# A change to a kernel

A Trainium2 kernel in raw Bass. Each change is traced through the code before it is run; then its result is given, and at the end why.

## The inputs

From the reference program:

~~~python
D_MODEL = 1024
BATCH = 1
SEQ = 256
DEPTH = 1
D_MIX = D_MODEL
HEAD_DIM = 64
RET_WIDTH = D_MIX // 2
SB_WIDTH = D_MIX - RET_WIDTH
N_RET_HEADS = RET_WIDTH // HEAD_DIM
N_SB_HEADS = SB_WIDTH // HEAD_DIM
RET_CHUNK = 128
SB_BLOCK = 128
ROPE_BASE = 10000.0
IN_COLS = 4 * RET_WIDTH + 3 * SB_WIDTH
N_KEYS = 128
N_EXPERTS = N_KEYS * N_KEYS
PEER_HEADS = 8
PEER_TOPK = 16
PEER_QDIM = 256
PEER_HALF = PEER_QDIM // 2
PEER_BLOCK = 128
EPS = 1e-6
N_ATTN_HEADS = 8
N_KV_GROUPS = 2
HEADS_PER_GROUP = N_ATTN_HEADS // N_KV_GROUPS
ATTN_WIDTH = N_ATTN_HEADS * HEAD_DIM
CONV_WIDTH = D_MODEL - ATTN_WIDTH
KV_WIDTH = N_KV_GROUPS * HEAD_DIM
N_BRANCH = 3
CMP_BLOCK = 32
CMP_STRIDE = 16
CMP_HIDDEN = 4 * HEAD_DIM
SEL_BLOCK = 64
SEL_TOPK = 16
WINDOW = 512
Q_BLOCK = 128
CONV_K = 3
D_FF = 4 * D_MODEL
IN_WIDTH = ATTN_WIDTH + 6 * KV_WIDTH + N_BRANCH * N_ATTN_HEADS + 3 * CONV_WIDTH
NEG = -1e30
FORCE_BONUS = 1e4
_drawn_inputs = setup_inputs
def setup_inputs(seed=0):
    out = dict(first_inputs(seed))
    for name, value in second_inputs(seed + 1).items():
        if name != "x":
            out[name + "_2"] = value
    return out
def setup_inputs(seed=0):
    import zlib
    import numpy as np
    out = dict(_drawn_inputs(seed))
    spreads = {}
    factors = {'g_mix_norm_2': 3.368,
     'g_q_2': 8.0,
     'g_k_2': 8.0,
     'b_cmp1_2': 8.0,
     'b_cmp2_2': 38.911,
     'g_out_2': 4.856,
     'g_ffn_norm_2': 4.425}
    for name, (base, spread) in spreads.items():
        noise = np.random.default_rng([zlib.crc32(name.encode()), seed]).standard_normal(out[name].shape)
        drawn = base * np.exp(spread * noise) if base else spread * noise
        out[name] = __import__('jax').numpy.asarray(drawn.astype(out[name].dtype))
    for name, factor in factors.items():
        out[name] = (out[name] * factor).astype(out[name].dtype)
    return out
~~~

## The kernel

This version passes the check below. Parts that the changes do not touch are left out, as marked.

~~~python
import itertools
from contextlib import ExitStack
import numpy as np
import concourse.bass as bass
from concourse import mybir
ALU = mybir.AluOpType
ACT = mybir.ActivationFunctionType
AX = mybir.AxisListType
F32 = mybir.dt.float32
F32R = mybir.dt.float32r
U32 = mybir.dt.uint32
I32 = mybir.dt.int32
P = 128
NB = 2
T = NB * P
D = 1024
KC = D // P
HD = 64
NH = 8
HW = NH * HD
CHUNK = 512
SLOT = KC * CHUNK
PARTS = 4
PART = SLOT // PARTS
RING = 2
# ... lines 26 to 28 left out
NKEY = 128
# ... lines 30 to 40 left out
NCMP = 15
CMPW = 32
CSTEP = 16
NPAIR = CMPW // 2
CF = 256
NG = 2
R = NH // NG
ZW = 2840
DFF = 4096
Z_Q, Z_KC, Z_VC, Z_KS, Z_VS, Z_KW, Z_VW, Z_G, Z_H, Z_C, Z_B = (
    0, 512, 640, 768, 896, 1024, 1152, 1280, 1304, 1816, 2328)
PAIRS = [(0, 0), (0, 1), (1, 1)]
# ... lines 53 to 58 left out
CONST = {}
def constants():
    i = np.arange(P)
    parts = {
# ... lines 63 to 67 left out
    dist = np.empty((P, NB, T))
# ... lines 69 to 79 left out
    parts["freq"] = np.tile(np.float32(10000.0) ** (-np.arange(half, dtype=np.float32) / np.float32(half)), (P, 1))
    parts["iota"] = np.tile(np.arange(NKEY), (P, 1))
    at, out = 0, []
# ... lines 83 to 105 left out
M_SHIFT, M_SCALE, M_SHIFT2, M_SCALE2 = 0, KC, 3 * KC, 4 * KC
G_1, G_2, G_MIX, G_OUT, G_FFN = range(5)
STREAM = (
# ... lines 109 to 133 stand in the diff
    def __call__(self, ins):
        self.n += 1
# ... lines 136 to 140 left out
def two_blocks(nc, a, out, stop=None):
    ctx = ExitStack()
    with ctx:
        def sb(name, shape, dt=F32):
            return ctx.enter_context(nc.sbuf_tensor(name, shape, dt))
        def sem(name):
            return ctx.enter_context(nc.semaphore(name))
# ... lines 148 to 150 left out
        h_tok = sb("h_tok", [P, NB, D])
# ... lines 152 to 168 left out
        st = sb("st", [P, 10, 16])
        cbias = sb("cbias", [P, 2, 2])
        w2 = sb("w2", [P, 2, 2, HD])
        b2 = sb("b2", [1, 2, HD])
        besti = sb("besti", [P, NB, 2, PH, PK], U32)
        gatec = sb("gatec", [P, NB, NH, 3])
        mx = sb("mx", [P, 2, NB, R])
        sm = sb("sm", [P, 2, NB, R])
        kcn = sb("kcn", [64, 2, HD])
        kcq = sb("kcq", [64, HD])
        kcst = sb("kcst", [64, 4])
        kcmpT = sb("kcmpT", [P, 64])
# ... lines 181 to 186 left out
        ps = ctx.enter_context(nc.psum_tensor("ps", [P, 8, 512], F32))
        psf = ps[:, :, :].rearrange("p b n -> p (b n)")
# ... lines 189 to 192 left out
        ident, ones = con("ident"), con("ones")
# ... lines 194 to 236 left out
        qT2 = arena[:, o:o + 1024].rearrange("p (c t) -> p c t", c=4)
        kT2 = arena[:, o + 1024:o + 2048].rearrange("p (r g t) -> p r g t", r=2, g=NG)
        kvA = arena[:, o + 2048:o + 3072].rearrange("p (v g t) -> p v g t", v=2, g=NG)
        blkT = arena[:, o + 3072:o + 4032].rearrange("p (v m c) -> p v m c", v=2, m=NPAIR)
        hdnT = arena[:, o + 4032:o + 4160].rearrange("p (f c) -> p f c", f=2)
        o += 4288
        ptile = arena[:, o:o + 3072].rearrange("p (k n) -> p k n", k=2)
        pT = arena[:, o + 3072:o + 4608].rearrange("p (k r t) -> p k r t", k=3, r=R)
        kdup = arena[:, o:o + 1024].rearrange("p (b r g u d) -> p b r g u d", b=NB, r=2, g=NG, u=2)
        o += 4608
        tmp = arena[:, o:o + 1024].rearrange("p (b n) -> p b n", b=NB)
        hdn_raw = arena[0:2 * NCMP, o:o + 2 * CF]
# ... lines 249 to 253 left out
        sh1 = h_tok[:, :, HW:D]
        sh2 = GATE2.rearrange("p (b n) -> p b n", b=NB)
        convw = late[:, 0:3 * HW].rearrange("p (k n) -> p k n", k=3)
        vbd = spare[:, 0:512].rearrange("p (g r d) -> p g r d", g=NG, r=R)
        pcmp = spare[:, 512:1024].rearrange("p (b h n) -> p b h n", b=NB, h=NH)
        pcT = spare[:, 1024:1536].rearrange("p (b g t) -> p b g t", b=NB, g=NG)
# ... lines 260 to 268 left out
        w_used = sem("w_used")
# ... lines 270 to 272 left out
        emptied_by = {"act": sem("emptied_by_act"), "dve": sem("emptied_by_dve")}
# ... lines 274 to 281 left out
        S = {n: sem(n) for n in names}
# ... lines 283 to 285 left out
        acts_landed = [sem(f"acts_landed{k}") for k in range(AHEAD)]
        block = ctx.enter_context(nc.Block())
# ... lines 288 to 294 stand in the diff
            first = j < ADA_FIRST
            if first:
# ... lines 297 to 305 left out
        def stands(eng, kind, j):
            n = NTH[kind, j]
            if kind in RAW:
                eng.wait_ge(w_used, RAW_BEFORE[n + 1])
            else:
                eng.wait_ge(parts_used, SPLIT_BEFORE[n + 1])
        def slot_left(eng, n):
            if STREAM[n][0] in RAW:
                eng.wait_ge(w_used, RAW_BEFORE[n + 1])
            else:
                eng.wait_ge(split_lo, SPLIT_BEFORE[n + 1])
        def part_of(kind, raw, u, cols=CHUNK):
            if kind in ("wq", "up"):
                return raw.rearrange("p (k n) -> p k n", n=CHUNK)[:, :, u * P:(u + 1) * P]
            part = raw[:, u * PART:(u + 1) * PART]
            return part.rearrange("p (k n) -> p k n", n=CHUNK)[:, :, 0:cols]
        def split_part(kind, v, u, cols=CHUNK):
# ... lines 323 to 330 stand in the diff
            return lambda k: gains[:, which, k:k + 1]
        def width(kind, j):
            return min(CHUNK, ZW - j * CHUNK) if kind == "win2" else CHUNK
        @block.sync
        def _(sp):
# ... lines 336 to 341 left out
            def weights(n):
                kind, j, _ = STREAM[n]
                slot = wring[:, n % RING, :]
# ... lines 345 to 358 left out
                else:
                    w = a[{"win": "w_in", "wout": "w_out", "wq": "w_query", "win2": "w_in2",
                           "wo": "w_o", "up": "w_up"}[kind]]
                    last = min((j + 1) * CHUNK, w.shape[1])
# ... lines 363 to 397 left out
            for u in range(2):
                sp.wait_ge(gates_stored[u], 16 * (T // 32))
# ... lines 400 to 405 left out
            for j in range(2, STEPS):
                weights(NTH["ex", j])
                if j + 2 >= AHEAD and j + 2 < STEPS:
                    sp.wait_ge(S["a_lo_ready"], (j + 3 - AHEAD) * PARTS)
# ... lines 410 to 417 left out
            sp.dma_start(late[:, 0:3 * HW], a["conv_w"].partition_broadcast(P)).then_inc(ld_late, 16)
# ... lines 419 to 425 left out
        def _(pe):
            def slot(n, inner):
# ... lines 428 to 438 stand in the diff
                    at = bank * 512 + GROUPS * j + g
                    mm = pe.matmul(psf[:, at:at + 1], sum_place[j][:, g * P:(g + 1) * P], ones[:, 0:1],
# ... lines 441 to 455 left out
            def split_landed(n, u):
                pe.wait_ge(split_lo, SPLIT_BEFORE[n] + u + 1)
            def token_part(kind, u, bank, cols):
                hi, lo = (split_part(kind, v, u, cols) for v in (w_hi, w_lo))
                for kk in range(2):
                    k = 2 * u + kk
                    for b in range(NB):
                        t = slice(b * P, (b + 1) * P)
                        o = ps[:, bank + b, 0:cols]
                        pe.matmul(o, hT_hi[:, k, t], hi[:, kk, :], start=(k == 0), stop=False)
                        pe.matmul(o, hT_hi[:, k, t], lo[:, kk, :], start=False, stop=False)
                        mm = pe.matmul(o, hT_lo[:, k, t], hi[:, kk, :], start=False, stop=(k == KC - 1))
                mm.then_inc(parts_used, 1)
            def column_part(bank, u):
                hi, lo = (v[:, u, :].rearrange("p (k n) -> p k n", n=P) for v in (w_hi, w_lo))
# ... lines 471 to 476 left out
            def row_part(u, first, last):
                hi, lo = (v[:, u, :].rearrange("p (s n) -> p s n", n=512) for v in (w_hi, w_lo))
# ... lines 479 to 486 left out
            def by_tokens(kind, j, rounds=None, parts=range(PARTS)):
                n = NTH[kind, j]
                bank = free_banks(n)
                for u in parts:
                    if rounds and u % 2 == 0:
# ... lines 492 to 497 stand in the diff
                for u in range(PARTS):
                    split_landed(n, u)
                    column_part(bank, u)
# ... lines 501 to 506 left out
            def turn_h(count, src, scale=lambda b, k: b):
                for b in range(NB):
                    pe.wait_ge(S["h_ready"], count - 1 + b)
# ... lines 510 to 518 left out
            def copied(r):
                pe.wait_ge(S["tr_copied_act"], r)
                pe.wait_ge(S["tr_copied_dve"], r)
            def head_scores(bank, b4):
                for n, (jb, ib) in enumerate(PAIRS):
                    for c in range(4):
                        lo = HD * b4
# ... lines 526 to 528 left out
            def head_values(bank, tile, v, b4):
                for hh in range(4):
                    col = (2 * hh + b4) * HD
# ... lines 532 to 645 left out
            for j in range(TURN_AFTER + 1, STEPS):
                n = NTH["dn", j]
                bank = free_banks(n)
# ... lines 649 to 654 left out
            pe.wait_ge(S["spread_out"], T // TT)
            for j in range(STEPS):
                for u in range(PARTS):
                    pe.wait_ge(S["a_lo_ready"], j * PARTS + u + 1)
# ... lines 659 to 666 stand in the diff
                    for b in range(NB):
                        at = 4 * 512 + (v * NG + g) * T + b * P
# ... lines 669 to 771 stand in the diff
                by_tokens("wo", j, 5 if j == 0 else None)
            turn_x(10)
            for half in range(2):
                h_stands(6, half)
            last = DFF // CHUNK - 1
            for j in range(last + 2):
                if j <= last:
                    by_columns("up", j)
                if j >= 1:
                    for u in range(PARTS):
                        pe.wait_ge(S["a_lo_ready"], (STEPS + j - 1) * PARTS + u + 1)
# ... lines 783 to 785 left out
        def _(act):
            own = Chain(act, act_own)
            def squares(b0, width, view, row):
                for b in range(NB):
                    act.activation(view(b)[1], view(b)[0], ACT.Square,
                                   accum_out=st[:, row, b0 + b:b0 + b + 1]).then_inc(S["sumsq"], 1)
            def add_squares(j, wait, count, junk):
                act.wait_ge(S[wait], count)
                cols = slice(j * CHUNK, (j + 1) * CHUNK)
                for b in range(NB):
                    act.activation(junk[:, b, 0:CHUNK], x_tok[:, b, cols], ACT.Square,
                                   accum_out=st[:, 0, NB * j + b:NB * j + b + 1]).then_inc(S["sumsq"], 1)
            def root(cols, src, dst, wait, count, done):
                act.wait_ge(S[wait], count)
# ... lines 800 to 803 left out
            def split(kind, j, acts=None, last=None, parts=range(PARTS)):
                n = NTH[kind, j]
                act.wait_ge(w_in_slot[n % RING], 16 * (n // RING + 1))
                for u in parts:
                    if acts is not None:
                        if last is not None:
                            act.wait_ge(parts_used, SPLIT_BEFORE[last] + u + 1)
                        act.copy(a_hi[:, u, :], acts[:, u, :]).then_inc(S["a_hi_ready"], 1)
                    if SPLIT_BEFORE[n]:
                        act.wait_ge(parts_used, SPLIT_BEFORE[n] + u + 1 - PARTS)
                    act.copy(split_part(kind, w_hi, u, width(kind, j)),
                             part_of(kind, wring[:, n % RING, :], u, width(kind, j))).then_inc(split_hi, 1)
# ... lines 816 to 918 left out
            def take_spread(turn):
# ... lines 920 to 925 left out
                act.copy(spread[u][:, :, e * TT:(e + 1) * TT],
                         psf[:, at:at + TT * NKEY].rearrange("p (t n) -> p n t", n=NKEY)).then_inc(S["spread_out"], 1)
# ... lines 928 to 931 left out
            for j in range(STEPS):
# ... lines 933 to 950 left out
                if j + 1 == TURN_AFTER - 2:
                    act.wait_ge(S["score_max"], NB)
                    act.activation(sel[:, :, 2, :], sel[:, :, 2, :], ACT.Exp).then_inc(S["exp_done"], 1)
# ... lines 954 to 958 left out
            for b in range(NB):
                act.wait_ge(S["x2_ready"], b + 1)
                act.activation(ptile[:, b, 0:D], x_tok[:, b, :], ACT.Square, accum_out=st[:, 0, b:b + 1])\
                    .then_inc(S["sumsq"], 1)
            root(NB, 1, 2, "var", 3, "std")
            h_round(4, gain=gain(G_MIX))
# ... lines 965 to 995 stand in the diff
                        src = src.unsqueeze(2).to_broadcast([P, NG, R, NCMP])
# ... lines 997 to 1039 stand in the diff
            h_round(5, gain=gain(G_OUT))
            split("wo", 1)
            for j in range(2):
# ... lines 1043 to 1047 left out
            for j in range(DFF // CHUNK + 1):
# ... lines 1049 to 1053 left out
                if j < DFF // CHUNK:
                    b0 = pair("up", j)
                    if j >= 2:
                        act.wait_ge(S["a_lo_ready"], (STEPS + j - 1) * PARTS)
# ... lines 1058 to 1060 left out
        def _(pool):
# ... lines 1062 to 1072 left out
            pool.wait_ge(emptied_by["act"], emptied_count("win", R_K))
            for b in range(NB):
# ... lines 1075 to 1082 left out
                pool.tensor_tensor(dst[:, :, 1, :], dst[:, :, 1, :], rot[1], ALU.add).then_inc(S["rot_ready"], 1)
# ... lines 1084 to 1088 left out
            pool.wait_ge(emptied_by["act"], emptied_count("win2", 4))
            u = z[:, :, Z_H:Z_H + HW]
            pool.tensor_tensor(u, z[:, :, Z_C:Z_C + HW], u, ALU.mult).then_inc(S["u_ready"], 1)
            pool.wait_ge(S["u_ready"], 1)
            for k, v in ((1, sh1), (2, sh2)):
                pool.dma_start(v[k:P, :, :], u[0:P - k, :, :]).then_inc(S["u_shifted"], 16)
# ... lines 1095 to 1101 stand in the diff
            own(pool.tensor_tensor(sh1, sh1, tap(1), ALU.mult))
# ... lines 1103 to 1108 stand in the diff
            own = Chain(dve, dve_own)
            def rstd(turn, n, width):
                dve.tensor_scalar(st[:, 1, 0:n], st[:, 0, 0:n], 1.0 / width, EPS, ALU.mult, ALU.add)\
# ... lines 1112 to 1114 left out
            def copy_round(r, dst):
                dve.wait_ge(S["tr_done"], r)
                dve.tensor_copy(dst, psf[:, 6 * 512:8 * 512]).then_inc(S["tr_copied_dve"], 1)
            def split(kind, j, acts=None, step=None, parts=range(PARTS)):
                n = NTH[kind, j]
                for u in parts:
                    if acts is not None:
                        act_rest(acts, u, step)
                    dve.wait_ge(split_hi, SPLIT_BEFORE[n] + u + 1)
                    hi, lo = (split_part(kind, v, u, width(kind, j)) for v in (w_hi, w_lo))
                    dve.tensor_tensor(lo, part_of(kind, wring[:, n % RING, :], u, width(kind, j)), hi, ALU.subtract)\
                        .then_inc(split_lo, 1)
# ... lines 1127 to 1425 left out
            dve.sem_inc(S["late_free"], 1)
            for n in range(next(placed), SPLIT_BEFORE[NTH["ex", 0]]):
                split("dn", STEPS - 1 - (SPLIT_BEFORE[NTH["ex", 0]] - 1 - n) // PARTS, parts=[n % PARTS])
            def weigh(j):
                act_j = acts_in[j % AHEAD].rearrange("p f (g t) -> p f g t", t=16)
                gates = gates_in[:, j // 2 % 2, :, (j % 2) * EF:(j % 2 + 1) * EF, :].rearrange("p g f t -> p f g t")
                dve.wait_ge(acts_landed[j % AHEAD], 16 * (j // AHEAD + 1))
                dve.wait_ge(gates_landed[j // 2 % 2], 16 * (j // 4 + 1))
                dve.tensor_tensor(act_j, act_j, gates, ALU.mult).then_inc(S["weighed"], 1)
            def act_rest(source, u, step):
                dve.wait_ge(S["a_hi_ready"], step * PARTS + (u + 1))
# ... lines 1437 to 1445 left out
            for b in range(NB):
                own(dve.tensor_tensor(h_tok[:, b, :], psf[:, 1024 * (2 + b):1024 * (3 + b)], GATE2, ALU.mult))
                dve.tensor_tensor(x_tok[:, b, :], x_tok[:, b, :], h_tok[:, b, :], ALU.add).then_inc(S["x2_ready"], 1)
            scales(3, NB, D, 8)
# ... lines 1450 to 1456 stand in the diff
            head_sums(4, zq, sqq)
            def key_sums(r):
# ... lines 1459 to 1472 stand in the diff
                for hi in range(2):
                    win = kvA[:, v, :, :].rearrange("p g (n m two) -> p two m g n", two=2, m=8)
                    code = peT[:, v, 8 * hi:8 * hi + 8].unsqueeze(2).unsqueeze(2).to_broadcast([P, 8, NG, NCMP])
# ... lines 1476 to 1486 stand in the diff
            dve.tensor_tensor(zq, zq, head_gain(3), ALU.mult)
            for r in range(2):
                spread_r = st[:, 9, 4 * r:4 * r + 4].rearrange("p (b g) -> p b g", b=NB)
                own(dve.tensor_tensor(zk[r], zk[r], spread_r.unsqueeze(3).to_broadcast([P, NB, NG, HD]), ALU.mult))
                for b in range(NB):
                    ins = dve.tensor_tensor(kdup[:, b, r, :, :, :],
                                            zk[r][:, b, :, :].unsqueeze(2).to_broadcast([P, NG, 2, HD]),
                                            small[:, 5 + r, :].unsqueeze(1).unsqueeze(1).to_broadcast([P, NG, 2, HD]),
# ... lines 1495 to 1518 stand in the diff
                    return dve.tensor_tensor(dst, src, c, ALU.mult)
                t = tmp[:, :, 0:coef.shape[2] * HD].rearrange("p b (h d) -> p b h d", d=HD)
                own(dve.tensor_tensor(t, src, c, ALU.mult))
                return dve.tensor_tensor(dst, dst, t, ALU.add)
            oh = heads(h_tok[:, :, 0:HW])
# ... lines 1524 to 1540 stand in the diff
                dve.wait_ge(S["kstd"], 1)
                own(dve.reciprocal(kcst[:, 3:4], kcst[:, 2:3]))
                own(dve.scalar_tensor_tensor(kcn[:, 0, :], kcn[:, 0, :], kcst[:, 3:4], small[0:64, 4, :],
                                             ALU.mult, ALU.mult))
                dve.tensor_copy(kcn[:, 1, :], kcn[:, 0, :]).then_inc(S["kcn_ready"], 1)
            def by_head(v):
                return v.rearrange("p (b h) n -> p b h n", b=NB)
            def compressed_scores():
                dve.wait_ge(S["cs_done"], 1)
# ... lines 1550 to 1556 stand in the diff
                own(dve.tensor_reduce(cst[:, 0, :], pcs, AX.X, ALU.max))
                dve.tensor_tensor(pcs, pcs, cst[:, 0, :].unsqueeze(2).to_broadcast([P, NB * NH, CSTEP]),
                                  ALU.subtract).then_inc(S["c_max"], 1)
            def compressed_weights():
                lo, hi = CONST["cmask"]
                mask = const[:, lo:hi].rearrange("p (b n) -> p b n", b=NB)
                dve.wait_ge(S["c_exp"], 1)
                dst = pcmp[:, :, :, 0:CSTEP]
                dve.tensor_tensor(dst, by_head(pcs), mask.unsqueeze(2).to_broadcast([P, NB, NH, CSTEP]), ALU.mult)\
                    .then_inc(S["c_ready"], 1)
                dve.wait_ge(S["c_ready"], 1)
                total, coef = (cst[:, k, :].rearrange("p (b h) -> p b h", b=NB) for k in (1, 2))
                own(dve.tensor_reduce(total, dst, AX.X, ALU.add))
                own(dve.tensor_scalar(total, total, 1e-30, None, ALU.max))
# ... lines 1571 to 1591 stand in the diff
            split("wo", 1)
            for j in range(2):
# ... lines 1594 to 1598 left out
                dve.sem_inc(emptied_by["dve"], 1)
                dve.sem_inc(S["x1_ready"], 1)
# ... lines 1601 to 1603 left out
            for j in range(DFF // CHUNK + 1):
# ... lines 1605 to 1608 left out
                if j < DFF // CHUNK:
                    t = uT[:, j % 2, :, :].rearrange("p f t -> p (f t)")
                    dve.wait_ge(emptied_by["act"], emptied_count("up", j))
# ... lines 1612 to 1665 left out
~~~

## The check

Each version is built for the chip and then run in the instruction-level simulator with its race detector on. The run must end, and the outputs must be finite and agree with the reference within bounds. A version can fail by a data race, a semaphore race, a deadlock, NaN or inf, wrong values, a read of memory that it has not written, or a refusal by the build. The simulator fills memory that was never written with NaN and refuses most reads of bytes that still belong to an earlier tile. The race detector takes semaphore waits and drains, with what follows from them, as order. Queue order serves between TensorE's matmuls and transposes, except in the row-tile case below; on another engine it does not order a compute instruction's write after an earlier compute instruction's read, whatever the distance. It also counts as data races, when nothing orders them, two engines on one PSUM bank and 32-partition quadrant, reads included; two matmuls from different row tiles of one tiling mode into one bank and quadrant; and two Pool instructions in which different Q7 cores both read or both write the same 16 partitions, the cores being counted from each operand's start partition. A wait on an engine's compute instruction covers its earlier compute instructions. Most reads of SBUF or PSUM bytes last written under another tensor's name are refused, padding included.

## Change 1, to the kernel above

~~~diff
--- before.py
+++ after.py
@@ -109,25 +109,31 @@
     [("win", j, "act") for j in WIN] + [("wout", j, "dve") for j in range(2)]
     + [("wq", j, "act") for j in range(4)] + [("dn", j, "act") for j in range(STEPS)]
     + [("ex", j, None) for j in range(STEPS)]
-    + [("win2", j, "act") for j in range(6)] + [("cmp", j, None) for j in range(2)]
+    + [("win2", j, "act") for j in range(4)] + [("cmp", j, None) for j in range(2)]
+    + [("win2", j, "act") for j in range(4, 6)]
     + [("wo", j, "dve") for j in range(2)]
     + [("up", 0, "act")]
     + [x for j in range(1, 8) for x in (("up", j, "act"), ("down", j - 1, None))] + [("down", 7, None)]
 )
 NTH = {(k, j): n for n, (k, j, _) in enumerate(STREAM)}
 def emptied():
-    found, count, place = {}, {"act": 0, "dve": 0}, 0
-    for n, (_, _, who) in enumerate(STREAM):
+    found, count, last = {}, {"act": 0, "dve": 0}, {0: None, 1: None}
+    pair = 0
+    for n, (kind, j, who) in enumerate(STREAM):
         if who:
             count[who] += 1
-            found[n] = (place, who, count[who])
-            place += 1
+            if kind != "win2" or j < 3:
+                pair = 1 - pair if found else 0
+            elif j == 3:
+                pair = PAIR_BESIDE
+            found[n] = (pair, who, count[who], last[pair])
+            last[pair] = (who, count[who])
     return found
+PAIR_BESIDE = 1
 RAW = ("cmp",)
 SPLIT_BEFORE = [sum(k not in RAW for k, _, _ in STREAM[:n]) * PARTS for n in range(len(STREAM) + 1)]
 RAW_BEFORE = [sum(k in RAW for k, _, _ in STREAM[:n]) for n in range(len(STREAM) + 1)]
 EMPTIED = emptied()
-BY_PLACE = {p: (who, c) for p, who, c in EMPTIED.values()}
 class Chain:
     def __init__(self, eng, sem):
         self.eng, self.sem, self.n = eng, sem, 0
@@ -288,7 +294,7 @@
         def emptied_count(kind, j):
             return EMPTIED[NTH[kind, j]][2]
         def pair(kind, j):
-            return 2 * (EMPTIED[NTH[kind, j]][0] % 2)
+            return 2 * EMPTIED[NTH[kind, j]][0]
         def ada_rows(j):
             return a["ada_w"][:, j * CHUNK:(j + 1) * CHUNK].rearrange("(k p) n -> p k n", p=P)
         def ada_landed(eng, j):
@@ -323,8 +329,6 @@
             if kind in ("wq", "up"):
                 return v[:, u, :].rearrange("p (k n) -> p k n", n=P)
             return v[:, u, :].rearrange("p (k n) -> p k n", n=CHUNK)[:, :, 0:cols]
-        def bank_set(i):
-            return 4 - 4 * (i % 2)
         def column(v, first):
             return lambda k: v[:, first + k:first + k + 1]
         def gain(which):
@@ -428,11 +432,10 @@
                 pe.wait_ge(w_in_slot[n % RING], 16 * (n // RING + 1))
                 return wring[:, n % RING, :].rearrange("p (k n) -> p k n", n=inner)
             def free_banks(n):
-                place = EMPTIED[n][0]
-                if place >= 2:
-                    who, count = BY_PLACE[place - 2]
-                    pe.wait_ge(emptied_by[who], count)
-                return 2 * (place % 2)
+                pair_of, _, _, before = EMPTIED[n]
+                if before:
+                    pe.wait_ge(emptied_by[before[0]], before[1])
+                return 2 * pair_of
             def ada_columns(j, bank):
                 pe.wait_ge(S["ada_summed"], summed(j))
                 for g in range(GROUPS):
@@ -492,6 +495,11 @@
                         h_stands(rounds, u // 2)
                     split_landed(n, u)
                     token_part(kind, u, bank, width(kind, j))
+            def token_parts(kind, j, parts):
+                n = NTH[kind, j]
+                for u in parts:
+                    split_landed(n, u)
+                    token_part(kind, u, pair(kind, j), width(kind, j))
             def by_columns(kind, j):
                 n = NTH[kind, j]
                 bank = free_banks(n)
@@ -659,8 +667,13 @@
                     split_landed(NTH["ex", j], u)
                     row_part(u, j == 0 and u == 0, j == STEPS - 1 and u == PARTS - 1)
             turn_x(6)
-            for j in range(3):
+            for j in range(2):
                 by_tokens("win2", j, 4 if j == 0 else None)
+            def win2_parts(j, parts):
+                if 0 in parts:
+                    free_banks(NTH["win2", j])
+                token_parts("win2", j, parts)
+            win2_parts(2, [0, 1])
             pe.wait_ge(S["kv_ready"], 1)
             for v in range(2):
                 for g in range(NG):
@@ -669,103 +682,131 @@
                         mm = pe.transpose(psf[:, at:at + P],
                                           kvdup[:, b, v, g, :, :].rearrange("p u d -> p (u d)"), ident)
             mm.then_inc(S["c_tr"], 1)
-            for j in (3, 4, 5):
-                by_tokens("win2", j)
+            win2_parts(2, [2, 3])
+            pe.wait_ge(S["blk_ready"], 1)
+            def compress(v):
+                w = slot(NTH["cmp", v], CF)
+                for m in range(NPAIR):
+                    mm = pe.matmul(ps[0:2 * NCMP, 0, v * CF:(v + 1) * CF], blkT[:, v, m, :], w[:, m, :],
+                                   start=(m == 0), stop=(m == NPAIR - 1))
+                mm.then_inc(w_used, 1)
+            compress(0)
+            win2_parts(3, [0, 1])
             pe.wait_ge(S["kv_ready"], 2)
             pe.wait_ge(S["kv_copied"], 1)
             turn_round(lambda k, b: z[:, b, k * P:(k + 1) * P] if k < 4 else
                        kdup[:, b, (k - 4) // 2, (k - 4) % 2, :, :].rearrange("p u d -> p (u d)"), KC)
-            pe.wait_ge(emptied_by["act"], emptied_count("win2", 5))
-            pe.wait_ge(S["blk_ready"], 1)
-            for v in range(2):
-                w = slot(NTH["cmp", v], CF)
-                for m in range(NPAIR):
-                    mm = pe.matmul(ps[0:2 * NCMP, 3, v * CF:(v + 1) * CF], blkT[:, v, m, :], w[:, m, :],
-                                   start=(m == 0), stop=(m == NPAIR - 1))
-                mm.then_inc(w_used, 1)
+            compress(1)
+            def scores(i, b):
+                br, lo, n = i // 2, HD * (i % 2), (b + 1) * P
+                if i:
+                    pe.wait_ge(S["pt_out"], 2 * (i - 1) + b + 1)
+                for r in range(R):
+                    at = (4 + b) * 512 + r * n
+                    mm = pe.matmul(psf[:, at:at + n], qT2[lo:lo + HD, r, b * P:(b + 1) * P],
+                                   kT2[lo:lo + HD, br, r // 2, 0:n], start=True, stop=True)
+                mm.then_inc(S["s_done"], 1)
+            def turn_weights(i, b):
+                pt = ptile[:, i % 2, :]
+                pe.wait_ge(S["p_ready"], 2 * i + b + 1)
+                for n, (jb, ib) in enumerate(PAIRS):
+                    if ib == b:
+                        for r in range(R):
+                            lo = r * P if b == 0 else 512 + r * T + jb * P
+                            at = (4 + n) * 512 + r * P
+                            mm = pe.transpose(psf[:, at:at + P], pt[:, lo:lo + P], ident)
+                mm.then_inc(S["pt_done"], 1)
+            def values(i, b):
+                pe.wait_ge(S["pt_out"], 2 * i + b + 1)
+                if i and b == 0:
+                    pe.wait_ge(S["o_out"], i)
+                for r in range(R):
+                    col = (Z_VS, Z_VW)[i // 2] + (r // 2) * HD
+                    v = [z[:, k, col:col + HD] for k in range(NB)]
+                    o = psf[:, 7 * 512 + (b * R + r) * HD:7 * 512 + (b * R + r + 1) * HD]
+                    if b == 0:
+                        mm = pe.matmul(o, pT[:, 0, r, :], v[0], start=True, stop=True)
+                    else:
+                        pe.matmul(o, pT[:, 1, r, :], v[0], start=True, stop=False)
+                        mm = pe.matmul(o, pT[:, 2, r, :], v[1], start=False, stop=True)
+                mm.then_inc(S["o_done"], 1)
             copied(3)
-            def scores(i):
-                br, lo = i // 2, HD * (i % 2)
-                for r in range(R):
-                    for b in range(NB):
-                        at = bank_set(i) * 512 + (r * P if b == 0 else 512 + r * T)
-                        mm = pe.matmul(psf[:, at:at + (b + 1) * P], qT2[lo:lo + HD, r, b * P:(b + 1) * P],
-                                       kT2[lo:lo + HD, br, r // 2, 0:(b + 1) * P], start=True, stop=True)
-                mm.then_inc(S["s_done"], 1)
-            def weigh(i):
-                br, pt, bank = i // 2, ptile[:, i % 2, :], bank_set(i)
-                pe.wait_ge(S["p_ready"], i + 1)
-                for n, (jb, ib) in enumerate(PAIRS):
-                    for r in range(R):
-                        lo = r * P if ib == 0 else 512 + r * T + jb * P
-                        at = (bank + n) * 512 + r * P
-                        mm = pe.transpose(psf[:, at:at + P], pt[:, lo:lo + P], ident)
-                mm.then_inc(S["pt_done"], 1)
-                pe.wait_ge(S["pt_out"], i + 1)
-                if i >= 2:
-                    pe.wait_ge(S["o_out"], i - 1)
-                elif i == 0:
-                    pe.wait_ge(S["c_max"], 1)
-                for r in range(R):
-                    col = (Z_VS, Z_VW)[br] + (r // 2) * HD
-                    v = [z[:, b, col:col + HD] for b in range(NB)]
-                    o = ps[:, bank + 3, :]
-                    pe.matmul(o[:, r * HD:(r + 1) * HD], pT[:, 0, r, :], v[0], start=True, stop=True)
-                    at = (R + r) * HD
-                    pe.matmul(o[:, at:at + HD], pT[:, 1, r, :], v[0], start=True, stop=False)
-                    mm = pe.matmul(o[:, at:at + HD], pT[:, 2, r, :], v[1], start=False, stop=True)
-                mm.then_inc(S["o_done"], 1)
-            scores(0)
+            scores(0, 0)
+            scores(0, 1)
             pe.wait_ge(S["hdn_raw_out"], 1)
             for c in range(4):
-                at = 7 * 512 + 320 + c * 32
+                at = 512 + 320 + c * 32
                 mm = pe.transpose(psf[:, at:at + 2 * NCMP], hdn_raw[:, c * P:(c + 1) * P], ident[0:2 * NCMP, 0:2 * NCMP])
             mm.then_inc(S["hdn_turned"], 1)
-            scores(1)
+            win2_parts(3, [2])
             pe.wait_ge(S["hdn_out"], 1)
             pe.wait_ge(ld_cmp, 64)
             for f in range(2):
-                pe.matmul(ps[0:64, 7, 0:HD], hdnT[:, f, :], w2[:, 0, f, :], start=(f == 0), stop=False)
-            pe.matmul(ps[0:64, 7, 0:HD], ones[0:1, 0:64], b2[:, 0, :], start=False, stop=True)
+                pe.matmul(ps[0:64, 1, 0:HD], hdnT[:, f, :], w2[:, 0, f, :], start=(f == 0), stop=False)
+            pe.matmul(ps[0:64, 1, 0:HD], ones[0:1, 0:64], b2[:, 0, :], start=False, stop=True)
             for g in range(NG):
-                o = ps[:, 7, (2 + g) * HD:(3 + g) * HD]
+                o = ps[:, 1, (2 + g) * HD:(3 + g) * HD]
                 for f in range(2):
                     pe.matmul(o, hdnV[:, f, g, :, :].rearrange("p r n -> p (r n)"), w2[:, 1, f, :],
                               start=(f == 0), stop=False)
                 mm = pe.matmul(o, ones[0:1, :], b2[:, 1, :], start=False, stop=True)
             mm.then_inc(S["kcmp"], 1)
+            win2_parts(3, [3])
+            turn_weights(0, 0)
+            turn_weights(0, 1)
+            win2_parts(4, [0])
+            values(0, 0)
+            values(0, 1)
+            scores(1, 0)
+            scores(1, 1)
+            win2_parts(4, [1])
             pe.wait_ge(S["kcn_ready"], 1)
             pe.wait_ge(S["vcmp_out"], 1)
-            pe.transpose(ps[:, 7, 256:320], kcn[:, :, :].rearrange("p u d -> p (u d)"), ident[0:64, 0:64])\
+            pe.transpose(ps[:, 1, 256:320], kcn[:, :, :].rearrange("p u d -> p (u d)"), ident[0:64, 0:64])\
                 .then_inc(S["c_tr"], 1)
+            win2_parts(4, [2])
+            turn_weights(1, 0)
             pe.wait_ge(S["kct_copied"], 1)
             for b in range(NB):
                 for h in range(NH):
                     lo, g = HD * (h % 2), h // R
-                    at = (3 + 4 * (h % 2)) * 512 + (b * R + h // 2) * CSTEP
+                    at = (h % 2) * 512 + (b * R + h // 2) * CSTEP
                     mm = pe.matmul(psf[:, at:at + CSTEP], qT2[lo:lo + HD, h // 2, b * P:(b + 1) * P],
                                    kcmpT[lo:lo + HD, g * 32:g * 32 + CSTEP], start=True, stop=True)
             mm.then_inc(S["cs_done"], 1)
-            weigh(0)
-            scores(2)
-            weigh(1)
-            scores(3)
-            weigh(2)
+            win2_parts(4, [3])
+            turn_weights(1, 1)
+            values(1, 0)
+            scores(2, 0)
+            win2_parts(5, [0])
+            values(1, 1)
+            scores(2, 1)
+            win2_parts(5, [1, 2])
+            turn_weights(2, 0)
+            win2_parts(5, [3])
             pe.wait_ge(S["c_ready"], 1)
             for b in range(NB):
                 for g in range(NG):
-                    at = 4 * 512 + (b * NG + g) * P
+                    at = (b * NG + g) * P
                     mm = pe.transpose(psf[:, at:at + P],
                                       pcmp[:, b, g * R:(g + 1) * R, :].rearrange("p r n -> p (r n)"), ident)
             mm.then_inc(S["c_tr"], 1)
-            weigh(3)
+            turn_weights(2, 1)
+            values(2, 0)
+            scores(3, 0)
+            values(2, 1)
+            scores(3, 1)
             pe.wait_ge(S["c_out"], 1)
             for b in range(NB):
                 for g in range(NG):
-                    at = (5 + b) * 512 + g * 256
+                    at = b * 512 + g * 256
                     mm = pe.matmul(psf[:, at:at + 256], pcT[:, b, g, :],
                                    vbd[:, g, :, :].rearrange("p r d -> p (r d)"), start=True, stop=True)
             mm.then_inc(S["co_done"], 1)
+            turn_weights(3, 0)
+            turn_weights(3, 1)
+            values(3, 0)
+            values(3, 1)
             turn_h(8, lambda b, k: h_tok[:, b, k * P:(k + 1) * P] if k < 4 else z[:, b, Z_H + (k - 4) * P:Z_H + (k - 3) * P],
                    lambda b, k: b if k < 4 else 2 + b)
             for j in range(2):
@@ -965,31 +1006,29 @@
             def take_win2(j):
                 b0, n = pair("win2", j), width("win2", j)
                 empty("win2", j, z[:, :, j * CHUNK:j * CHUNK + n], ps[:, b0:b0 + 2, 0:n])
-            for j in range(3):
+            for j in range(2):
                 split("win2", j + 1)
                 take_win2(j)
+            split("win2", 3, parts=range(0, 2))
             act.wait_ge(S["c_tr"], 1)
             kv = psf[:, 4 * 512:6 * 512].rearrange("p (v g t) -> p v g t", v=2, g=NG)
             act.copy(kvA[0:64, :, :, :], kv[0:64, :, :, :])
             act.copy(kvA[64:P, :, :, 0:T - 1], kv[64:P, :, :, 1:T]).then_inc(S["kv_copied"], 1)
-            split("win2", 4)
-            take_win2(3)
+            split("win2", 3, parts=range(2, PARTS))
+            take_win2(2)
             root(32, 4, 6, "zrms", 1, "zstd")
             act.wait_ge(emptied_by["act"], emptied_count("win2", 2))
             act.activation(gatec[:, :, :, :].rearrange("p b h k -> p b (h k)"), z[:, :, Z_G:Z_H], ACT.Sigmoid)\
                 .then_inc(S["ret_gate"], 1)
-            split("win2", 5)
-            take_win2(4)
-            take_win2(5)
             copy_round(3, qT2.rearrange("p c t -> p (c t)"))
+            split("win2", 4, parts=[0, 1])
+            stands(act, "cmp", 1)
+            act.copy(hdn_raw, ps[0:2 * NCMP, 0, :]).then_inc(S["hdn_raw_out"], 1)
             act.wait_ge(ld_cmp, 64)
-            act.wait_ge(S["blk_ready"], 1)
-            stands(act, "cmp", 1)
-            act.copy(hdn_raw, ps[0:2 * NCMP, 3, :]).then_inc(S["hdn_raw_out"], 1)
             act.wait_ge(S["hdn_turned"], 1)
             for v in range(2):
                 for f in range(2):
-                    at = 7 * 512 + 320 + (2 * v + f) * 32
+                    at = 512 + 320 + (2 * v + f) * 32
                     src = psf[:, at:at + 2 * NCMP].rearrange("p (g n) -> p g n", g=NG)
                     dst = hdnT[:, f, :].rearrange("p (g n) -> p g n", g=NG)[:, :, 0:NCMP]
                     if v == 1:
@@ -997,43 +1036,63 @@
                         dst = hdnV[:, f, :, :, 0:NCMP]
                     ins = act.activation(dst, src, ACT.Gelu_apprx_tanh, bias=cbias[:, v, f:f + 1])
             ins.then_inc(S["hdn_out"], 1)
+            def exp_batch(i, b):
+                act.wait_ge(S["s_max"], 2 * i + b + 1)
+                n = (b + 1) * P
+                for r in range(R):
+                    t = ptile[:, i % 2, b * 512 + r * n:b * 512 + (r + 1) * n]
+                    ins = act.activation(t, t, ACT.Exp, bias=mx[:, i % 2, b, r:r + 1],
+                                         accum_out=sm[:, i % 2, b, r:r + 1])
+                ins.then_inc(S["p_ready"], 1)
+            def take_turned(i, b):
+                act.wait_ge(S["pt_done"], 2 * i + b + 1)
+                if i:
+                    act.wait_ge(S["o_done"], 2 * (i - 1) + b + 1)
+                act.copy(pT[:, b:2 * b + 1].rearrange("p k r t -> p (k r t)"),
+                         psf[:, (4 + b) * 512:(5 + 2 * b) * 512]).then_inc(S["pt_out"], 1)
+            exp_batch(0, 0)
+            exp_batch(0, 1)
+            split("win2", 4, parts=[2])
+            take_win2(3)
+            take_turned(0, 0)
+            take_turned(0, 1)
             act.wait_ge(S["kvar"], 1)
             act.activation(kcst[:, 2:3], kcst[:, 1:2], ACT.Sqrt).then_inc(S["kstd"], 1)
             for g in range(NG):
                 for r in range(R):
-                    ins = act.copy(vbd[32 * r:32 * r + 32, g, r, :], ps[32 * r:32 * r + 32, 7, (2 + g) * HD:(3 + g) * HD])
+                    ins = act.copy(vbd[32 * r:32 * r + 32, g, r, :], ps[32 * r:32 * r + 32, 1, (2 + g) * HD:(3 + g) * HD])
             ins.then_inc(S["vcmp_out"], 1)
-            def exp_batch(i):
-                act.wait_ge(S["s_max"], i + 1)
-                for b in range(NB):
-                    for r in range(R):
-                        lo, n = (r * P, P) if b == 0 else (512 + r * T, T)
-                        t = ptile[:, i % 2, lo:lo + n]
-                        ins = act.activation(t, t, ACT.Exp, bias=mx[:, i % 2, b, r:r + 1],
-                                             accum_out=sm[:, i % 2, b, r:r + 1])
-                ins.then_inc(S["p_ready"], 1)
-            def take_turned(i):
-                act.wait_ge(S["pt_done"], i + 1)
-                if i >= 1:
-                    act.wait_ge(S["o_done"], i)
-                base = bank_set(i) * 512
-                act.copy(pT.rearrange("p k r t -> p (k r t)"), psf[:, base:base + 3 * 512]).then_inc(S["pt_out"], 1)
-            exp_batch(0)
+            split("win2", 4, parts=[3])
+            split("win2", 5, parts=[0])
+            exp_batch(1, 0)
+            split("win2", 5, parts=[1])
+            exp_batch(1, 1)
             act.wait_ge(S["c_tr"], 2)
-            act.copy(kcmpT[:, :], ps[:, 7, 256:320]).then_inc(S["kct_copied"], 1)
+            act.copy(kcmpT[:, :], ps[:, 1, 256:320]).then_inc(S["kct_copied"], 1)
+            split("win2", 5, parts=[2])
+            take_turned(1, 0)
+            take_win2(4)
+            take_turned(1, 1)
             act.wait_ge(S["c_max"], 1)
             act.activation(pcs, pcs, ACT.Exp).then_inc(S["c_exp"], 1)
-            take_turned(0)
-            for i in range(1, 4):
-                exp_batch(i)
-                take_turned(i)
+            split("win2", 5, parts=[3])
+            exp_batch(2, 0)
+            exp_batch(2, 1)
+            take_turned(2, 0)
+            take_win2(5)
+            take_turned(2, 1)
             act.wait_ge(S["c_tr"], 3)
-            act.copy(pcT.rearrange("p b g t -> p (b g t)"), ps[:, 4, :]).then_inc(S["c_out"], 1)
+            act.copy(pcT.rearrange("p b g t -> p (b g t)"), ps[:, 0, :]).then_inc(S["c_out"], 1)
+            exp_batch(3, 0)
+            exp_batch(3, 1)
+            for b in range(NB):
+                take_turned(3, b)
             act.wait_ge(S["conv_out"], 1)
+            for b in range(NB):
+                act.activation(sh1[:, b, :], z[:, b, Z_H:Z_H + HW], ACT.Square, accum_out=st[:, 0, 2 + b:3 + b])
             act.wait_ge(S["o_out"], 5)
             for b in range(NB):
-                act.activation(tmp[:, b, :], h_tok[:, b, 0:HW], ACT.Square, accum_out=st[:, 0, b:b + 1])
-                act.activation(sh1[:, b, :], z[:, b, Z_H:Z_H + HW], ACT.Square, accum_out=st[:, 0, 2 + b:3 + b])\
+                act.activation(tmp[:, b, :], h_tok[:, b, 0:HW], ACT.Square, accum_out=st[:, 0, b:b + 1])\
                     .then_inc(S["sumsq"], 1)
             root(4, 1, 2, "var", 4, "std")
             split("wo", 0)
@@ -1095,7 +1154,6 @@
                 pool.dma_start(v[0:k, 1, :], u[P - k:P, 0, :]).then_inc(S["u_shifted"], 16)
             pool.wait_ge(ld_late, 16)
             pool.wait_ge(S["u_shifted"], 64)
-            pool.wait_ge(emptied_by["act"], emptied_count("win2", 5))
             def tap(k):
                 return convw[:, k, :].unsqueeze(1).to_broadcast([P, NB, HW])
             own(pool.tensor_tensor(u, u, tap(2), ALU.mult))
@@ -1103,6 +1161,7 @@
             own(pool.tensor_tensor(sh2, sh2, tap(0), ALU.mult))
             own(pool.tensor_tensor(sh1, sh1, sh2, ALU.add))
             own(pool.tensor_tensor(u, u, sh1, ALU.add))
+            pool.wait_ge(emptied_by["act"], emptied_count("win2", 5))
             pool.tensor_tensor(u, u, z[:, :, Z_B:Z_B + HW], ALU.mult).then_inc(S["conv_out"], 1)
         @block.vector
         def _(dve):
@@ -1450,7 +1509,6 @@
             split("win2", 0, parts=range(PARTS - 1, PARTS))
             h_round(4, gain=gain(G_MIX))
             split("win2", 1)
-            split("win2", 2)
             zq = heads(z[:, :, Z_Q:Z_Q + HW])
             zk = [heads(z[:, :, c:c + NG * HD]) for c in (Z_KS, Z_KW)]
             dve.wait_ge(emptied_by["act"], emptied_count("win2", 0))
@@ -1459,14 +1517,16 @@
                 tk = tmp_k
                 own(dve.tensor_tensor(tk, zk[r], zk[r], ALU.mult))
                 return dve.tensor_reduce(st[:, 5, 4 * r:4 * r + 4].rearrange("p (b g) -> p b g", b=NB), tk, AX.X, ALU.add)
+            split("win2", 2, parts=[0])
             dve.wait_ge(emptied_by["act"], emptied_count("win2", 1))
             for v, c in enumerate((Z_KC, Z_VC)):
                 for b in range(NB):
                     src = z[:, b, c:c + NG * HD].rearrange("p (g d) -> p g d", g=NG)
                     ins = dve.tensor_copy(kvdup[:, b, v, :, :, :], src.unsqueeze(2).to_broadcast([P, NG, 2, HD]))
             ins.then_inc(S["kv_ready"], 1)
+            split("win2", 2, parts=range(1, PARTS))
             own(key_sums(0))
-            split("win2", 3)
+            split("win2", 3, parts=range(0, 2))
             dve.wait_ge(S["kv_copied"], 1)
             dve.wait_ge(ld_cmp, 64)
             for v in range(2):
@@ -1476,11 +1536,10 @@
                     dst = blkT[:, v, 8 * hi:8 * hi + 8, :].rearrange("p m (g n) -> p m g n", g=NG)
                     ins = dve.tensor_tensor(dst, win[:, 0, :, :, hi:hi + NCMP], code, ALU.add)
             ins.then_inc(S["blk_ready"], 1)
-            split("win2", 4)
+            split("win2", 3, parts=range(2, PARTS))
             dve.wait_ge(emptied_by["act"], emptied_count("win2", 2))
             own(key_sums(1))
             dve.tensor_scalar(st[:, 4:6, :], st[:, 4:6, :], 1.0 / HD, EPS, ALU.mult, ALU.add).then_inc(S["zrms"], 1)
-            split("win2", 5)
             dve.wait_ge(S["zstd"], 1)
             own(dve.reciprocal(st[:, 8:10, :], st[:, 6:8, :]))
             own(dve.tensor_tensor(zq, zq, over_heads(8), ALU.mult))
@@ -1495,24 +1554,22 @@
                                             ALU.mult)
             ins.then_inc(S["kv_ready"], 1)
             copy_round(3, kT2.rearrange("p r g t -> p (r g t)"))
-            def bias_batch(i):
-                pt, base = ptile[:, i % 2, :], bank_set(i) * 512
-                dve.wait_ge(S["s_done"], i + 1)
+            def bias_batch(i, b):
+                n = (b + 1) * P
+                pt = ptile[:, i % 2, b * 512:b * 512 + R * n]
+                dve.wait_ge(S["s_done"], 2 * i + b + 1)
                 if i >= 2:
-                    dve.wait_ge(S["pt_done"], i - 1)
+                    dve.wait_ge(S["pt_done"], 2 * (i - 2) + b + 1)
                 lo, hi = CONST["dist"]
                 dist = const[:, lo:hi].rearrange("p (b s) -> p b s", b=NB)
-                for b in range(NB):
-                    for r in range(R):
-                        at, n = (r * P, P) if b == 0 else (512 + r * T, T)
-                        slope = 2.0 ** -(2 * r + i % 2 + 1)
-                        ins = dve.scalar_tensor_tensor(pt[:, at:at + n], dist[:, b, 0:n], slope,
-                                                       psf[:, base + at:base + at + n], ALU.mult, ALU.add)
+                for r in range(R):
+                    slope = 2.0 ** -(2 * r + i % 2 + 1)
+                    at = (4 + b) * 512 + r * n
+                    ins = dve.scalar_tensor_tensor(pt[:, r * n:(r + 1) * n], dist[:, b, 0:n], slope,
+                                                   psf[:, at:at + n], ALU.mult, ALU.add)
                 own(ins)
-                dve.tensor_reduce(mx[:, i % 2, 0, :], pt[:, 0:512].rearrange("p (r s) -> p r s", r=R), AX.X, ALU.max,
-                                  negate=True)
-                dve.tensor_reduce(mx[:, i % 2, 1, :], pt[:, 512:1536].rearrange("p (r s) -> p r s", r=R), AX.X,
-                                  ALU.max, negate=True).then_inc(S["s_max"], 1)
+                dve.tensor_reduce(mx[:, i % 2, b, :], pt.rearrange("p (r s) -> p r s", r=R), AX.X, ALU.max,
+                                  negate=True).then_inc(S["s_max"], 1)
             def add_branch(coef, src, dst, fresh):
                 c = coef.unsqueeze(3).to_broadcast([P, NB, coef.shape[2], HD])
                 if fresh:
@@ -1524,17 +1581,17 @@
             def take_out(i):
                 br, par = i // 2, i % 2
                 s = sm[:, i % 2, :, :]
-                dve.wait_ge(S["p_ready"], i + 1)
+                dve.wait_ge(S["p_ready"], 2 * i + 2)
                 own(dve.tensor_scalar(s, s, 1e-30, None, ALU.max))
                 own(dve.reciprocal(s, s))
                 own(dve.tensor_tensor(s, s, gatec[:, :, par::2, br + 1], ALU.mult))
-                dve.wait_ge(S["o_done"], i + 1)
-                own(add_branch(s, ps[:, bank_set(i) + 3, :].rearrange("p (b r d) -> p b r d", b=NB, r=R),
+                dve.wait_ge(S["o_done"], 2 * i + 2)
+                own(add_branch(s, ps[:, 7, :].rearrange("p (b r d) -> p b r d", b=NB, r=R),
                                oh[:, :, par::2, :], br == 0))
                 dve.sem_inc(S["o_out"], 1)
             def compressed_norm():
                 dve.wait_ge(S["kcmp"], 1)
-                own(dve.tensor_copy(kcn[:, 0, :], ps[0:64, 7, 0:HD]))
+                own(dve.tensor_copy(kcn[:, 0, :], ps[0:64, 1, 0:HD]))
                 own(dve.tensor_tensor(kcq[:, :], kcn[:, 0, :], kcn[:, 0, :], ALU.mult))
                 own(dve.tensor_reduce(kcst[:, 0:1], kcq[:, :], AX.X, ALU.add))
                 dve.tensor_scalar(kcst[:, 1:2], kcst[:, 0:1], 1.0 / HD, EPS, ALU.mult, ALU.add).then_inc(S["kvar"], 1)
@@ -1550,7 +1607,7 @@
                 lo, hi = CONST["cdist"]
                 dist = const[:, lo:hi].rearrange("p (b n) -> p b n", b=NB)
                 for h in range(NH):
-                    raw = ps[:, 3 + 4 * (h % 2), 0:NB * R * CSTEP].rearrange("p (b h n) -> p b h n", b=NB, n=CSTEP)
+                    raw = ps[:, h % 2, 0:NB * R * CSTEP].rearrange("p (b h n) -> p b h n", b=NB, n=CSTEP)
                     ins = dve.scalar_tensor_tensor(by_head(pcs)[:, :, h, :], dist, 2.0 ** -(h + 1),
                                                    raw[:, :, h // 2, :], ALU.mult, ALU.add)
                 own(ins)
@@ -1571,21 +1628,32 @@
                 own(dve.reciprocal(total, total))
                 own(dve.tensor_tensor(coef, total, gatec[:, :, :, 0], ALU.mult))
                 return coef
-            bias_batch(0)
+            split("win2", 4, parts=[0, 1])
+            bias_batch(0, 0)
+            bias_batch(0, 1)
+            split("win2", 4, parts=[2])
             compressed_norm()
-            bias_batch(1)
-            compressed_scores()
-            coef = compressed_weights()
+            split("win2", 4, parts=[3])
+            split("win2", 5, parts=[0])
+            bias_batch(1, 0)
+            bias_batch(1, 1)
+            split("win2", 5, parts=[1])
             dve.wait_ge(S["ret_gate"], 2)
             take_out(0)
-            bias_batch(2)
+            split("win2", 5, parts=[2])
+            compressed_scores()
+            split("win2", 5, parts=[3])
+            bias_batch(2, 0)
+            coef = compressed_weights()
             take_out(1)
-            bias_batch(3)
+            bias_batch(2, 1)
+            bias_batch(3, 0)
             take_out(2)
+            bias_batch(3, 1)
+            dve.wait_ge(S["co_done"], 1)
+            own(add_branch(coef, psf[:, 0:2 * 512].rearrange("p (b h d) -> p b h d", b=NB, d=HD), oh, False))
+            dve.sem_inc(S["o_out"], 1)
             take_out(3)
-            dve.wait_ge(S["co_done"], 1)
-            own(add_branch(coef, psf[:, 5 * 512:7 * 512].rearrange("p (b h d) -> p b h d", b=NB, d=HD), oh, False))
-            dve.sem_inc(S["o_out"], 1)
             scales(4, 2 * NB, HW, 10)
             split("wo", 0)
             h_round(5, gain=gain(G_OUT))
~~~

### Trace

1. Hunks in order.
 - STREAM places cmp 0/1 between win2 3 and win2 4. `emptied` now records (pair, who, count, previous user of that pair). `pair`, `free_banks` follow it and `bank_set` goes.
 - PE: new `token_parts`/`win2_parts`. Compress moves from bank 3 to bank 0, hdn/kcmp/kcn from bank 7 to bank 1, compressed scores from banks 3/7 to 0/1, pcmp turn from bank 4 to 0, co from banks 5/6 to 0/1. Scores, turned weights and values are cut per (i, b) over banks 4, 5-6 and 7.
 - ACT: the same cut. The `blk_ready` wait goes, the win2 splits are interleaved, and the sh1 squares come before `o_out`.
 - Pool: the win2 5 wait moves to just before the Z_B product.
 - DVE: splits interleaved, `bias_batch(i, b)`, waits `2 * i + 2`, co banks 0/1 before take_out(3).

2. Pairs. IN_COLS 3584 / 512 gives 7 win chunks (WIN itself is left out). There are 2 wout, 4 wq and 16384 / 512 = 32 dn steps (a part holds 128 rows of 1024, so a step holds 512). That makes 45 entries before win2 0, so win2 0, 1, 2 get pairs 1, 0, 1. win2 3 is set to `PAIR_BESIDE = 1`, and 4 and 5 keep pair 1. Is pair 0 really free at compress(0)? Its last user is win2 1. PE has passed `kv_ready` 1, and DVE increments that after `emptied_count("win2", 1)`. Banks 0 and 1 are empty. wo 0 takes pair 0 next, after h rounds that follow the co read on DVE.

3. Ring of two slots. With win2 0 at N: win2 2 = N+2, win2 3 = N+3, cmp 0 = N+4, cmp 1 = N+5, win2 4 = N+6, win2 5 = N+7. cmp 0 reuses win2 2's slot after its `split_lo`, cmp 1 reuses win2 3's, win2 4 waits for `w_used` 1 and win2 5 for 2. compress(0) and (1) each increment `w_used` once. The issuing loop on SP is left out, so its order cannot be read. The helpers take their counts from STREAM.

4. First splits. ACT splits win2 3 parts 0,1, needing win2 2 parts 0,1 consumed. PE does those before waiting `kv_ready`. DVE's part 1 of win2 2 comes after the kv_ready increment, which needs only take_win2(1). Then c_tr 1, kv_copied, blk_ready. PE runs win2 2 parts 2,3, already split on DVE after kv_ready. ACT then splits win2 3 parts 2,3, and cmp 1 can load. No cycle.

5. Does the removed ACT `blk_ready` wait lose an order? ACT waits `stands(act, "cmp", 1)`, w_used 2, and PE waited blk_ready before compress(0). The order survives. `ld_cmp` is still waited before `cbias` is read.

6. Bank 1 chain. The hdn turn goes to columns 320-447, then ACT Gelu, `hdn_out`, then PE kcmp/v at 0-63 and 128-255. DVE reads quadrants 0-1 while ACT reads all four for vbd: a collision? ACT waits `kvar` first, incremented after DVE's copy of `ps[0:64, 1, 0:HD]` in its own chain. The kcn transpose waits `kcn_ready` and `vcmp_out`. ACT copies it, and cs waits `kct_copied`.

7. Row tiles. cs puts lo=0 in bank 0 and lo=64 in bank 1. Bank 1 last saw the kcn transpose on rows 0-63, finished through c_tr 2 and kct_copied. scores(1,b), on rows 64-127, follows scores(0,b) in banks 4-6 behind `pt_out`. No two row tiles are in flight in one bank.

8. Batch addresses. b=0: scores in bank 4, 4x128. b=1: 5*512 + r*256, banks 5-6. Turned: n=0 in bank 4, n=1,2 in banks 5,6. The copy `psf[:, (4+b)*512:(5+2*b)*512]` gives 4..5 and 5..7, matching `pT[:, b:2*b+1]` of 1 and 2 blocks. ptile ranges 0:512 and 512:1536 match width 1536.

9. Counts. i=0: s_done 1,2; p_ready 1,2; pt_done 1,2; o_done 1,2. i=2: bias_batch(2,0) waits pt_done 1, s_done 5; exp waits s_max 5; take_turned(2,0) waits pt_done 5, o_done 3. i=3, b=1: s_done 8, p_ready 8, pt_out 8, o_done 8. All four semaphores rise in (i,b) order on their engines.

10. sm/mx reuse. exp(2,0) writes sm[0,0], and take_out(0) stands before bias_batch(2,0) on DVE, so s_max 5 covers it. take_out(1) stands before bias_batch(3,0). mx[0] is rewritten after pt_done 1, which follows ACT's exp. Bank 7: values(i,0) waits o_out 1, 2, 3, reached by take_out(0), (1), (2). co gives 4 and take_out(3) gives 5.

11. Deadlock, middle. PE win2 4 part 0 waits win2 3 emptied, and ACT take_win2(3) needs PE part 3, which stands before turn_weights(0,0). DVE `compressed_norm` waits kstd, which follows ACT's take_turned(0,1); that needs only p_ready 2. ACT split 5 part 0 needs win2 4 part 0 consumed, with its low part already made. ACT c_tr 2 needs kcn_ready, given. take_win2(4) needs PE part 3, past cs, whose kct_copied is earlier on ACT. DVE split 5 part 3 follows c_max, which DVE has already given.

12. Deadlock, late. DVE take_out(1) needs o_done 4: values(1,1) after win2 5 part 0, after take_win2(4). bias(2,1) gives s_max 6, and ACT then does exp(2,1), take_turned(2,0), take_win2(5). PE win2 5 part 3 precedes the c_ready wait. bias(3,0) needs scores(3,0): pt_out 5 and o_out 2, both reachable. c_out stands on ACT before exp(3,0), so co and DVE's co_done come through. It ends.

13. Banks 0/1 late. The pcmp turn waits c_ready; DVE's cs reads precede c_max, c_exp, c_ready. co waits c_out, after ACT's read of bank 0. DVE reads after co_done while ACT reads banks 4-6.

14. Pool: u is 1304:1816, inside win2 2 and 3, and Z_C ends at 2328, inside win2 4, all emptied. Z_B reaches 2840 and keeps the win2 5 wait. ACT's early sh1 squares wait `conv_out` and write h_tok 512:1024, beside `oh` at 0:512. Each later tmp square increments sumsq, two in all, and covers the sh1 ones. ACT's squares touch tmp only after o_out 5.

15. Weighing. No printed line leaves a race, a cycle or a wrong address. The riskiest new access is PE's compress into bank 0 while win2 2 drains in banks 2-3, closed by the kv_ready wait and the pair count of step 2. What remains open is the hidden SP load order and the hidden first use of `spare`. The forecast is that the version passes.

Verdict before the run: it passes the check (chance of passing: 85 in 100).

### Result

The version passed the check. It also gave the right result on a Trainium2 chip.

## Why change 1 passed

A near version deadlocked:

~~~text
DeadlockException: Deadlock detected!
simulate(): machine quiescent with 8 timeline(s) still parked — deadlock:
  Core 0: DVE waits for ACT, ACT waits for SP, SP waits for PE, PE waits for DVE.
  Core 0: DVE is stuck at I-13553 (TensorTensor, kernel.py:1185): split_hi (Sem118) is 320 and must be >= 321. ACT I-10490 (TensorCopy, kernel.py:855) would add 1, but comes 1 instruction after I-10489, where ACT is stuck; 83 more instructions would add to it.
  Core 0: ACT is stuck at I-10489 (EventSemaphore, just before kernel.py:855): w_in_slot0 (Sem115) is 656 and must be >= 672. SP I-366 (DMACopy, kernel.py:369) would add 16, but SP is stuck at it; 10 more instructions would add to it.
[cut]
~~~

From that version to this one (the hunks that bear on the fault; 7 others are left out):

~~~diff
--- before.py
+++ after.py
@@ -110,6 +110,6 @@
     + [("wq", j, "act") for j in range(4)] + [("dn", j, "act") for j in range(STEPS)]
     + [("ex", j, None) for j in range(STEPS)]
-    + [("win2", j, "act") for j in range(3)] + [("cmp", j, None) for j in range(2)]
-    + [("win2", j, "act") for j in range(3, 6)]
+    + [("win2", j, "act") for j in range(4)] + [("cmp", j, None) for j in range(2)]
+    + [("win2", j, "act") for j in range(4, 6)]
     + [("wo", j, "dve") for j in range(2)]
     + [("up", 0, "act")]
@@ -680,7 +683,7 @@
                                           kvdup[:, b, v, g, :, :].rearrange("p u d -> p (u d)"), ident)
             mm.then_inc(S["c_tr"], 1)
-            token_parts("win2", 2, range(2, PARTS))
+            win2_parts(2, [2, 3])
             pe.wait_ge(S["blk_ready"], 1)
-            for v in range(2):
+            def compress(v):
                 w = slot(NTH["cmp", v], CF)
                 for m in range(NPAIR):
~~~

The easiest place to break is the order of ring loads. With `RING = 2`, 7 + 2 + 4 + 32 + 32 = 77 entries precede win2 0. The near version put the two cmp entries straight after win2 2, so cmp 0 was entry 80 and win2 3 entry 82, both in slot 0.

The message fits. ACT wants `w_in_slot0` at 16 * (82 // 2 + 1) = 672, and DVE wants `split_hi` at 80 * 4 + 1 = 321, which is win2 3 part 0. SP may load entry 82 only once `w_used` shows cmp 0 consumed. PE does that after `pe.wait_ge(S["blk_ready"], 1)`, likely where it waits. DVE increments `blk_ready` only after `split("win2", 3, parts=range(0, 2))`, where it is stuck. That is the printed cycle.

Now `[("win2", j, "act") for j in range(4)] + [("cmp", j, None) for j in range(2)]` makes win2 3 entry 80. It takes over the slot of win2 1, entry 78, and needs only `split_lo` 79 * 4 = 316, which DVE reaches before `blk_ready`. The cmps become 81 and 82, and win2 4 (83) waits for cmp 0, which is consumed by then. The rule comes from the code's slot waits and the message. The separate effect of the other moved lines is not run.

The trace in hindsight. The forecast was right. Steps 3 and 4 decided it: the ring numbering N+3 to N+7 is correct (80 to 84 with N = 77), and so is the walk through `blk_ready`. They are incomplete: neither says what the load of win2 3 itself waits for, namely DVE's `split_lo` of win2 1, the point on which the near version failed. Step 15 names the bank 0 access as riskiest instead.

Step 2's count of 45 emptied entries holds; with the 32 ex entries it gives the message's 77. Step 3 left SP's order open, and step 15 left open that order and the first use of `spare`; the passing run settles both for the simulator, and the chip gave the right result.

To carry over. When loads in a small ring are reordered, number the entries and find whose slot each load takes over. Then check that the engine freeing that slot does not wait for a signal which another engine gives only after using the new load.
